# A change to a kernel

A Trainium2 kernel in raw Bass. Each change is traced through the code before it is run; then its result is given, and at the end why.

## The inputs

From the reference program:

~~~python
D_MODEL = 1024
BATCH = 1
SEQ = 1024
DEPTH = 1
DEC_BATCH = 8
DEC_SEQ = 16
PAST_LEN = 512
CHUNK = 64
LEFT_CHUNKS = 8
BAND_CHUNKS = LEFT_CHUNKS + 1
HEAD_DIM = 64
N_HEADS_A = 8
N_HEADS_B = 8
D_A = N_HEADS_A * HEAD_DIM
D_B = N_HEADS_B * HEAD_DIM
D_MIX = D_A + D_B
N_IDX_HEADS = 8
IDX_DIM = 32
TOPK_MAX = 256
MAX_REL = 128
N_REL = 2 * MAX_REL + 1
D_FF = 2816
ROPE_THETA = 10000.0
EPS = 1e-6
Q_BLOCK = 128
PROJ_SIZES = (D_A, D_A, D_A, D_B, D_B, D_B, N_IDX_HEADS * IDX_DIM, IDX_DIM, N_IDX_HEADS)
D_IN = sum(PROJ_SIZES)
kernel_name = "hybrid_chunk_band_dsa_streaming_step"
_drawn_inputs = setup_inputs
def setup_inputs(seed: int = 0) -> dict:
    key = jax.random.key(seed)
    ks = jax.random.split(key, 20)
    f32 = jnp.float32
    nrm = lambda k, shape, scale: jax.random.normal(k, shape, f32) * scale
    a_len = min(LEFT_CHUNKS * CHUNK, PAST_LEN)
    return {
        "x_prompt": nrm(ks[0], (BATCH, SEQ, D_MODEL), 1.0),
        "x_sample": nrm(ks[1], (DEC_BATCH, DEC_SEQ, D_MODEL), 1.0),
        "cache_a_k": nrm(ks[2], (DEPTH, DEC_BATCH, a_len, N_HEADS_A, HEAD_DIM), 1.0),
        "cache_a_v": nrm(ks[3], (DEPTH, DEC_BATCH, a_len, N_HEADS_A, HEAD_DIM), 1.0),
        "cache_b_k": nrm(ks[4], (DEPTH, DEC_BATCH, PAST_LEN, N_HEADS_B, HEAD_DIM), 1.0),
        "cache_b_v": nrm(ks[5], (DEPTH, DEC_BATCH, PAST_LEN, N_HEADS_B, HEAD_DIM), 1.0),
        "cache_idx_k": nrm(ks[6], (DEPTH, DEC_BATCH, PAST_LEN, IDX_DIM), 1.0),
        "ffn1_norm": 1.0 + nrm(ks[7], (DEPTH, D_MODEL), 0.01),
        "ffn1_w_gate": nrm(ks[8], (DEPTH, D_MODEL, D_FF), D_MODEL ** -0.5),
        "ffn1_w_up": nrm(ks[9], (DEPTH, D_MODEL, D_FF), D_MODEL ** -0.5),
        "ffn1_w_down": nrm(ks[10], (DEPTH, D_FF, D_MODEL), D_FF ** -0.5),
        "mix_norm": 1.0 + nrm(ks[11], (DEPTH, D_MODEL), 0.01),
        "w_in": nrm(ks[12], (DEPTH, D_MODEL, D_IN), D_MODEL ** -0.5),
        "rel_bias": nrm(ks[13], (DEPTH, N_HEADS_A, N_REL), 0.1),
        "w_out": nrm(ks[14], (DEPTH, D_MIX, D_MODEL), D_MIX ** -0.5),
        "ffn2_norm": 1.0 + nrm(ks[15], (DEPTH, D_MODEL), 0.01),
        "ffn2_w_gate": nrm(ks[16], (DEPTH, D_MODEL, D_FF), D_MODEL ** -0.5),
        "ffn2_w_up": nrm(ks[17], (DEPTH, D_MODEL, D_FF), D_MODEL ** -0.5),
        "ffn2_w_down": nrm(ks[18], (DEPTH, D_FF, D_MODEL), D_FF ** -0.5),
        "final_norm": 1.0 + nrm(ks[19], (D_MODEL,), 0.01),
    }
def setup_inputs(seed=0):
    import zlib
    import numpy as np
    out = dict(_drawn_inputs(seed))
    spreads = {}
    factors = {'ffn1_norm': 6.085,
     'mix_norm': 4.82,
     'rel_bias': 8.0,
     'ffn2_norm': 37.512,
     'final_norm': 32.196,
     'cache_a_k': 7.082,
     'cache_a_v': 8.0,
     'cache_b_v': 2.819}
    for name, (base, spread) in spreads.items():
        noise = np.random.default_rng([zlib.crc32(name.encode()), seed]).standard_normal(out[name].shape)
        drawn = base * np.exp(spread * noise) if base else spread * noise
        out[name] = __import__('jax').numpy.asarray(drawn.astype(out[name].dtype))
    for name, factor in factors.items():
        out[name] = (out[name] * factor).astype(out[name].dtype)
    return out
~~~

## The kernel

This version passes the check below. Parts that the changes do not touch are left out, as marked.

~~~python
from contextlib import ExitStack
import numpy as np
import concourse.bass as bass
from concourse import mybir
F32 = mybir.dt.float32
F32R = mybir.dt.float32r
BF16 = mybir.dt.bfloat16
ALU = mybir.AluOpType
ACT = mybir.ActivationFunctionType
AX = mybir.AxisListType
P = 128
D = 1024
KT = D // P
SEQ, DEC_B, DEC_S, PAST = 1024, 8, 16, 512
NP = SEQ // P
# ... lines 16 to 26 left out
IH, ID = 8, 32
TOPK = 256
SEL_S = min(TOPK, (PAST + DEC_S) // 4)
# ... lines 30 to 33 left out
N_IDX = IH * ID + ID + IH
# ... lines 35 to 51 left out
class TileNorm:
    SLOTS = NT + 5
    def __init__(self, nc, ctx, tag, at, st, x_sb, xT, ident, g_dram, y=None):
        self.x_sb, self.xT, self.ident, self.g_dram, self.st, self.y = x_sb, xT, ident, g_dram, st, y
        place = Plan(nc, tag, at)
        self.xn = place("xn", [P, 2, D], F32)
        self.g_bc = place("g", [P, D], F32)
        self.junk = place("junk", [P, D], F32)
        sem = lambda n: ctx.enter_context(nc.semaphore(f"{tag}_{n}"))
# ... lines 61 to 145 left out
def ffn_phase(nc, tag, at_selb, at, x_sb, xT, st, ident, load_x, g_dram, wg, wu, wd, g_next, prefetch, store):
# ... lines 147 to 150 left out
    with ExitStack() as ctx:
        sem = lambda n: ctx.enter_context(nc.semaphore(f"{tag}_{n}"))
# ... lines 153 to 166 left out
        after = TileNorm(nc, ctx, tag + "b", raws.at, st, x_sb, xT, ident, g_next, y)
# ... lines 168 to 171 left out
        py = [ctx.enter_context(nc.psum_tensor(f"{tag}_py{i}", [P, 512], F32)) for i in range(3)]
# ... lines 173 to 266 left out
                dve.wait_ge(s_hh, n)
                dve.tensor_tensor(h_lo[:, f, cs], silu[:, k % 2, :], h_hi[:, f, cs].bitcast(F32), ALU.subtract).then_inc(s_h, 1)
        def dve_step(dve, i, more):
            dve_hidden(dve, i, 0)
            if more:
                dve_gate_up_lo(dve, i + 1, 0)
            dve_hidden(dve, i, 1)
            if more:
                dve_gate_up_lo(dve, i + 1, 1)
            for t in range(NT if more else TileNorm.SLOTS):
                if not more:
                    after.dve_lo(dve, t, pgu)
                for k in range(2 * t, 2 * t + 2) if t < NT else ():
                    xs = x_sb[:, t, (k % 2) * 512:(k % 2 + 1) * 512]
                    dve.wait_ge(s_y, NY * i + NY + k + 1)
                    dve.scalar_tensor_tensor(xs, py[k % 3][:], 0.5, xs, ALU.mult, ALU.add).then_inc(s_acc, 1)
                if not more:
                    after.dve(dve, t, x_done)
            if more:
                dve_down_lo(dve, i + 1)
        @block.vector
        def _(dve):
            dve.sem_inc(s_free, 2)
            dve.sem_inc(s_h, 2)
            dve.sem_inc(s_acc, 3)
            if load_x:
                for t in range(TileNorm.SLOTS):
                    first.dve_lo(dve, t, pgu)
                    first.dve(dve, t, x_loaded)
            dve_gate_up_lo(dve, 0, 0)
            dve_gate_up_lo(dve, 0, 1)
            dve_down_lo(dve, 0)
            with dve.Fori(0, FSTEPS - 1) as i:
                dve_step(dve, i, True)
            dve_step(dve, FSTEPS - 1, False)
        def pe_step(pe, i, more=True):
            for f in range(2):
                pe.wait_ge(s_gu, 2 * i + f + 1)
                for c in range(NCH):
                    k = NCH * f + c
                    cs = slice(c * CW, (c + 1) * CW)
                    pe.wait_ge(s_free, 2 * NCH * i + k + 1)
                    for w, out in ((sp_g, pg), (sp_u, pu)):
                        for kt in range(KT):
                            last = three_pass(pe, out[k % 2][:, 0:CW], (w[0][f][:, kt, :], w[1][f][:, kt, :]),
                                              (xT_hi[:, kt, cs], xT_lo[:, kt, cs]), kt == 0, kt == KT - 1)
                    last.then_inc(s_gud, 1)
            pe.wait_ge(s_dn, i + 1)
            for k in range(NY):
                t, half = k // 2, k % 2
                ts, hs = slice(t * P, (t + 1) * P), slice(half * 512, (half + 1) * 512)
                if k % (2 * CH) == 0:
                    pe.wait_ge(s_h, 2 * NCH * i + NCH + t // CH + 3)
                pe.wait_ge(s_acc, NY * i + k + 1)
                for f in range(2):
                    last = three_pass(pe, py[k % 3][:], (h_hi[:, f, ts], h_lo[:, f, ts]),
                                      (sp_d[0][:, f, hs], sp_d[1][:, f, hs]), f == 0, f == 1)
                last.then_inc(s_y, 1)
                if not more and half:
                    if t == 3:
                        pe.wait_ge(s_free, 2 + 2 * NCH * FSTEPS)
                    after.pe(pe, t, pgu)
            if not more:
                for t in range(NT, TileNorm.SLOTS):
                    after.pe(pe, t, pgu)
        @block.tensor
        def _(pe):
            pe.sem_inc(s_y, NY)
            if load_x:
                for t in range(TileNorm.SLOTS):
                    first.pe(pe, t, pgu)
                first.done(pe)
# ... lines 339 to 346 stand in the diff
IC = 4 * ID
SELB_AT = [P * t * (t + 1) // 2 for t in range(NP + 1)]
def rel_rows(dve, rb, ur, s, n0):
    dve.tensor_copy(ur[:, 0:4 * P], rb[:, 2 * MAXREL:2 * MAXREL + 1].broadcast_to([H, 4 * P])).then_inc(s, 1)
    dve.wait_ge(s, n0 + 1)
    dve.tensor_copy(ur[:, 4 * P - 1:6 * P - 1], rb[:, 2 * MAXREL:0:-1]).then_inc(s, 1)
    dve.tensor_copy(ur[:, 6 * P - 1:6 * P], rb[:, 0:1]).then_inc(s, 1)
def wi_phase(nc, at_x, at, x_sb, xT, ident, selb, late_acc, raw, s_raw, w_in, rel_bias, urel, cos, sin, cache_idx, x_mid, proj, idx_p, idx_s):
    tag = "w"
    xT_hi, xT_lo = xT
    w_v = w_in.rearrange("a (k p) n -> p (a k) n", p=P)
    proj_v = proj.rearrange("(t p) n -> p t n", p=P)
    with ExitStack() as ctx:
        sem = lambda n: ctx.enter_context(nc.semaphore(f"{tag}_{n}"))
        keep = Plan(nc, tag, at)
        keep.at += KT * N_IDX * 4
        w_hi = [keep(f"w_hi{i}", [P, KT, w], F32R) for i, w in enumerate((N_IDX, WC))]
        w_lo = [keep(f"w_lo{i}", [P, KT, w], F32R) for i, w in enumerate((N_IDX, WC))]
        stage = [keep(f"stage{i}", [P, NT, WC], F32) for i in range(2)]
        idx = keep("idx", [P, NT, N_IDX], F32)
        cs_t = keep("cos", [P, NT, HD // 2], F32)
        sn_t = keep("sin", [P, NT, HD // 2], F32)
        rx = Plan(nc, tag, keep.at)("rx", [P, 2, NT * WC // 2], F32)
        kc = keep("kc", [P, PAST // P, DEC_B, ID], F32)
        kcT = [keep(f"kcT{g}", [P, KS], F32) for g in range(2)]
        ksum = keep("ksum", [P, 2, P], F32)
        rb = keep("rb", [H, 2 * MAXREL + 1], F32)
        ur = keep("ur", [H, 6 * P], F32)
        kspread = keep("kspread", [P, DEC_B, ID], F32)
        ix = Plan(nc, tag, at_x)
        acc = [None, ix("acc1", [P, SEQ], F32)]
        acc[0] = ix("acc0", [P, SEQ], F32)
        qi4 = ix("qi4", [P, IH, 4, ID], F32R)
        own = ix("own", [P, DEC_B], F32)
        m8 = ix("m8", [P, 3, 8], F32)
        acc_s = ix("acc_s", [P, KS + 4], F32)
        kiT = ix("kiT", [P, SEQ], F32R)
        rx_i = Plan(nc, tag, at_x)("rx_i", [P, 2, NT * 9 * ID // 2], F32)
        spread = Plan(nc, tag, at_x)("spread", [P, IH, DEC_B, ID], F32)
        bdq = [Plan(nc, tag, ix.at + 4 * g * IH * P)(f"bdq{g}", [P, IH, P], F32) for g in range(2)]
        qiT = [ix(f"qiT{i}", [P, IH, P], F32R) for i in range(2)]
        ki4 = Plan(nc, tag, ix.at + 4 * SEQ)("ki4", [P, NP, 4, ID], F32R)
        relu = ix("relu", [P, 2, SEQ], F32)
        assert ix.at <= at_x + NT * D * 4
        assert keep.at <= at_end(0)
        pw = [ctx.enter_context(nc.psum_tensor(f"{tag}_pw{i}", [P, 512], F32)) for i in range(3)]
        ps = [ctx.enter_context(nc.psum_tensor(f"{tag}_ps{i}", [P, D], F32)) for i in range(2)]
        s_whi, s_wlo = sem("w_hi"), sem("w_split")
        s_grp, s_ev = sem("group_done"), sem("group_read")
        s_rot = sem("rope_step")
        s_rdy = [sem(f"stage_ready{i}") for i in range(2)]
        s_put = [sem(f"stage_stored{i}") for i in range(2)]
        s_xst = sem("x_stored")
        s_tab = sem("tables_loaded")
        s_kc = sem("cached_keys_loaded")
        s_iout = sem("idx_keys_stored")
        s_ich = sem("idx_step")
        s_rel, s_ur = sem("rel_bias_moved"), sem("ur_step")
        s_own = sem("own_mask")
        s_idx = sem("idx_rows_ready")
        s_pf, s_pd = sem("pair_filled"), sem("pair_read")
        s_rlf = sem("relu_read")
        s_q4 = sem("queries_expanded")
        s_sel = sem("selection_step")
        s_acc = sem("scores_step")
        TILES = list(range(TOPK // P, NP))
        PAIRS = [TILES[i:i + 2] for i in range(0, len(TILES), 2)]
        unit_of, n_units = {}, 0
        def take(key):
            nonlocal n_units
            unit_of[key] = n_units
            n_units += 1
        for key in ["keys", "bdq0", "bdq1", "kc", "kn"] + [("s", h) for h in range(IH)]:
            take(key)
        for t in TILES:
            take(("q", t))
            for h in range(IH):
                take((t, h))
        after_group = {}
# ... lines 426 to 435 stand in the diff
            return (c - 1) * WC
        block = ctx.enter_context(nc.Block())
        @block.sync
        def _(sp):
            sp.dma_start(rb[:], rel_bias[0]).then_inc(s_rel, 16)
            sp.dma_start(cs_t[:], cos.rearrange("(t p) f -> p t f", p=P)).then_inc(s_tab, 16)
            sp.dma_start(sn_t[:], sin.rearrange("(t p) f -> p t f", p=P)).then_inc(s_tab, 16)
            sp.dma_start(x_mid.rearrange("(t p) d -> p t d", p=P), x_sb[:]).then_inc(s_xst, 16)
            sp.wait_ge(s_ur, 3)
            sp.dma_start(urel, ur[:]).then_inc(s_rel, 16)
            for kt in range(PAST // P):
                sp.dma_start(kc[:, kt, :, :], cache_idx[0].rearrange("b (k p) d -> p k b d", p=P)[:, kt]).then_inc(s_kc, 16)
            sp.wait_ge(s_wlo, 1)
            sp.dma_start(raw[:, :, 0:WC], w_v[:, :, 0:WC]).then_inc(s_raw, 16)
            sp.wait_ge(s_idx, 1)
            sp.dma_start(idx_p.rearrange("a b (t p) d -> p (a b t) d", p=P), idx[:, 0:NP, IH * ID:IH * ID + ID]).then_inc(s_iout, 16)
            sp.dma_start(idx_s.rearrange("a b s d -> (a b s) d"), idx[:, NP, IH * ID:IH * ID + ID]).then_inc(s_iout, 16)
            with sp.Fori(1, NCHUNK) as c:
                sp.wait_ge(s_wlo, c + 1)
                sp.dma_start(raw[:, :, 0:WC], w_v[:, :, bass.ds(c * WC, WC)]).then_inc(s_raw, 16)
            sp.wait_ge(s_iout, 32)
            sp.wait_ge(s_xst, 16)
        def act_hi(act, c, slot, w):
            act.wait_ge(s_raw, 16 * c + 16)
            if not (isinstance(c, int) and c < 2):
                act.wait_ge(s_grp, NT * c - NT)
            act.activation(w_hi[slot][:, :, 0:w], raw[:, :, 0:w], ACT.Copy).then_inc(s_whi, 1)
        def act_unit(act, key, dst, src_cols, func, scale):
            u = unit_of[key]
            act.wait_ge(s_pf, u + 1)
            act.activation(dst, ps[u % 2][:, 0:src_cols] if len(dst.shape) == 2 else
                           ps[u % 2][:, 0:src_cols].rearrange("p (h c) -> p h c", c=P), func, scale=scale).then_inc(s_pd, 1)
        def act_index(act, key):
            if key == "keys":
                act_unit(act, key, kiT[:], SEQ, ACT.Copy, 1.0)
            elif key in ("bdq0", "bdq1"):
                act_unit(act, key, bdq[int(key[3])][:], D, ACT.Copy, 1.0)
            elif key == "kc":
                u = unit_of[key]
                act.wait_ge(s_pf, u + 1)
                for g in range(2):
                    i = act.activation(kcT[g][:, 0:PAST], ps[u % 2][:, g * PAST:(g + 1) * PAST], ACT.Copy)
                i.then_inc(s_pd, 1)
            elif key == "kn":
                act_unit(act, key, ksum[:], 2 * P, ACT.Copy, 1.0)
            elif key[0] == "q":
                n = tile_no[key[1]]
                if n >= 2:
                    act.wait_ge(s_pf, unit_of[(TILES[n - 2], IH - 1)] + 1)
                act_unit(act, key, qiT[n % 2][:], D, ACT.Copy, 1.0)
            else:
                r = relu_of[key]
                w = KS if key[0] == "s" else P * (key[0] + 1)
                if r >= 2:
                    act.wait_ge(s_rlf, r - 1)
                act_unit(act, key, relu[:, r % 2, 0:w], w, ACT.Relu, 1.0 / 16)
        def act_evac(act, c, slot, k):
            if not (isinstance(k, int) and k == 0):
                act.wait_ge(s_put[slot], 16 * k)
            for t in range(NT):
                act.wait_ge(s_grp, NT * c + t + 1)
                act.activation(stage[slot][:, t, :], pw[t % 3][:, 0:WC], ACT.Copy).then_inc(s_ev, 1)
                for key in after_group.get(NT * c - NT + t, ()) if isinstance(c, int) else ():
                    act_index(act, key)
        def act_step(act, i, last=False):
            act_hi(act, 2 * i + 2, 0, WC)
            act_evac(act, 2 * i + 1, 1, i)
            if not last:
                act_hi(act, 2 * i + 3, 1, WC)
            act_evac(act, 2 * i + 2, 0, i)
        @block.scalar
        def _(act):
            act_hi(act, 0, 0, N_IDX)
            for t in range(NT):
                act.wait_ge(s_grp, t + 1)
                act.activation(idx[:, t, :], pw[t % 3][:, 0:N_IDX], ACT.Copy).then_inc(s_ev, 1)
                if t == 2:
                    act_hi(act, 1, 1, WC)
            for i in range(3):
                act_step(act, i)
            with act.Fori(3, 5) as i:
                act_step(act, i)
            act_step(act, 5, True)
        def pool_lo(pool, c, slot, w):
            pool.wait_ge(s_whi, c + 1)
            pool.tensor_tensor(w_lo[slot][:, :, 0:w], raw[:, :, 0:w], w_hi[slot][:, :, 0:w].bitcast(F32), ALU.subtract).then_inc(s_wlo, 1)
        def rotate(eng, x, tmp, cosv, sinv, s, n0):
            half = x.shape[3] // 2
            x1, x2 = x[:, :, :, 0:half], x[:, :, :, half:2 * half]
            a, b = (tmp[:, q, 0:x.shape[1] * x.shape[2] * half].rearrange("p (t h f) -> p t h f", t=x.shape[1], h=x.shape[2]) for q in range(2))
            cb = cosv.unsqueeze(2).broadcast_to([P, x.shape[1], x.shape[2], half])
            sb_ = sinv.unsqueeze(2).broadcast_to([P, x.shape[1], x.shape[2], half])
            eng.tensor_tensor(a, x1, sb_, ALU.mult)
            eng.tensor_tensor(b, x2, sb_, ALU.mult).then_inc(s, 1)
            eng.wait_ge(s, n0 + 1)
            eng.tensor_tensor(x1, x1, cb, ALU.mult)
            eng.tensor_tensor(x2, x2, cb, ALU.mult).then_inc(s, 1)
            eng.wait_ge(s, n0 + 2)
            eng.tensor_tensor(x1, x1, b, ALU.subtract)
            return eng.tensor_tensor(x2, x2, a, ALU.add)
        def pool_chunk(pool, c, slot, k, rope, n_rope):
            pool.wait_ge(s_ev, NT * (c + 1))
            if rope:
                x = stage[slot][:].rearrange("p t (h f) -> p t h f", f=HD)
                rotate(pool, x, rx, cs_t[:], sn_t[:], s_rot, n_rope).then_inc(s_rdy[slot], 1)
                pool.wait_ge(s_rdy[slot], k)
            dst = proj_v[:, :, bass.ds((c - 1) * WC, WC)] if not isinstance(c, int) else proj_v[:, :, (c - 1) * WC:c * WC]
            pool.dma_start(dst, stage[slot][:]).then_inc(s_put[slot], 16)
        def pool_step(pool, i, rope=False, n=0, last=False):
            pool_lo(pool, 2 * i + 2, 0, WC)
            pool_chunk(pool, 2 * i + 1, 1, n + 1, rope, 4 * n)
            if not last:
                pool_lo(pool, 2 * i + 3, 1, WC)
# ... lines 549 to 562 stand in the diff
            pool_step(pool, 2)
            pool_step(pool, 3, True, 0)
            pool_step(pool, 4, True, 1)
            pool_step(pool, 5, last=True)
            for i in range(2):
                pool.wait_ge(s_put[i], 16 * NCHUNK // 2)
        def dve_expand_q(dve, t):
            n = tile_no[t]
            q = idx[:, t, 0:IH * ID].rearrange("p (h f) -> p h f", f=ID)
            if n:
                dve.wait_ge(s_pf, unit_of[("q", TILES[n - 1])] + 1)
            dve.tensor_copy(qi4[:, :, 0, :], q).then_inc(s_ich, 1)
            dve.tensor_copy(qi4[:, :, 1, :], q).then_inc(s_ich, 1)
            dve.wait_ge(s_ich, 20 + 4 * n + 1)
            hi = qi4[:, :, 0, :].bitcast(F32)
            dve.tensor_tensor(qi4[:, :, 2, :], q, hi, ALU.subtract).then_inc(s_ich, 1)
            dve.tensor_tensor(qi4[:, :, 3, :], q, hi, ALU.subtract).then_inc(s_ich, 1)
            dve.wait_ge(s_ich, 20 + 4 * n + 4)
            dve.sem_inc(s_q4, 1)
        n_acc = [0]
        def dve_scores(dve, a, t_idx, keys, n):
            for h in range(IH):
                r = relu_of[(keys, h)]
                w = idx[:, t_idx, IH * ID + ID + h:IH * ID + ID + h + 1]
                dve.wait_ge(s_pd, relu_unit[r] + 1)
                if h == 0:
                    i = dve.tensor_scalar(a[:, 0:n], relu[:, r % 2, 0:n], w, None, ALU.mult)
                else:
                    dve.wait_ge(s_acc, n_acc[0])
                    i = dve.scalar_tensor_tensor(a[:, 0:n], relu[:, r % 2, 0:n], w, a[:, 0:n], ALU.mult, ALU.add)
                i.then_inc(s_acc, 1)
                n_acc[0] += 1
                dve.wait_ge(s_acc, n_acc[0])
                dve.sem_inc(s_rlf, 1)
        relu_unit = {relu_of[k]: unit_of[k] for k in relu_of}
        n_sel = [0]
        def dve_select(dve, parts, rounds):
            n = len(parts)
            base = n_sel[0]
            for i in range(rounds):
                for q, (a, w) in enumerate(parts):
                    if i:
                        dve.wait_ge(s_sel, base + 2 * n * i - n + q + 1)
                    dve.max(m8[:, q, :], a[:, 0:w]).then_inc(s_sel, 1)
                for q, (a, w) in enumerate(parts):
                    dve.wait_ge(s_sel, base + 2 * n * i + q + 1)
                    dve.match_replace(out=a[:, 0:w], in_to_replace=m8[:, q, :], in_values=a[:, 0:w], imm_value=GONE).then_inc(s_sel, 1)
            n_sel[0] = base + 2 * n * rounds
# ... lines 611 to 619 stand in the diff
            dve.wait_ge(s_ev, NT)
            x = idx[:, :, 0:9 * ID].rearrange("p t (h f) -> p t h f", f=ID)
            rotate(dve, x, rx_i, cs_t[:, :, 0:HD // 2:2], sn_t[:, :, 0:HD // 2:2], s_ich, 0).then_inc(s_ich, 1)
            dve.wait_ge(s_ich, 3)
            dve.sem_inc(s_idx, 1)
            k = idx[:, 0:NP, IH * ID:IH * ID + ID]
            dve.tensor_copy(ki4[:, :, 0, :], k).then_inc(s_ich, 1)
            dve.tensor_copy(ki4[:, :, 2, :], k).then_inc(s_ich, 1)
            dve.wait_ge(s_ich, 5)
            for q in (1, 3):
                dve.tensor_tensor(ki4[:, :, q, :], k, ki4[:, :, 0, :].bitcast(F32), ALU.subtract).then_inc(s_ich, 1)
            dve.wait_ge(s_own, 3)
            q = idx[:, NP, 0:IH * ID].rearrange("p (h f) -> p h f", f=ID)
            dve.tensor_tensor(spread[:].rearrange("p h b f -> p h (b f)").rearrange("p h (b f) -> p h b f", b=DEC_B),
                              q.unsqueeze(2).broadcast_to([P, IH, DEC_B, ID]),
                              own[:].unsqueeze(1).unsqueeze(3).broadcast_to([P, IH, DEC_B, ID]), ALU.mult).then_inc(s_ich, 1)
            dve.tensor_tensor(kspread[:], idx[:, NP, IH * ID:IH * ID + ID].unsqueeze(1).broadcast_to([P, DEC_B, ID]),
                              own[:].unsqueeze(2).broadcast_to([P, DEC_B, ID]), ALU.mult).then_inc(s_ich, 1)
            few = SELB_AT[TOPK // P]
            dve.memset(selb[:, 0:few], 0.0).then_inc(s_ich, 1)
            dve.wait_ge(s_ich, 10)
            for t in range(TOPK // P):
                e = SELB_AT[t + 1]
                dve.memset(selb[0:CHUNK, e - CHUNK:e], NEG).then_inc(s_ich, 1)
            for _ in range(20 - 12):
                dve.sem_inc(s_ich, 1)
            dve.wait_ge(s_ich, 20)
            dve_expand_q(dve, TILES[0])
            dve.wait_ge(s_pd, unit_of["kn"] + 1)
            for g in range(2):
                dve.tensor_reduce(out=kcT[g][:, PAST:KS], in_=ksum[:, g, :].rearrange("p (b q) -> p q b", b=DEC_B),
                                  axis=AX.X, op=ALU.add).then_inc(s_own, 1)
            dve_scores(dve, acc_s, NP, "s", KS)
            dve.memset(acc_s[:, KS:KS + 4], FIRST).then_inc(s_acc, 1)
            n_acc[0] += 1
            def selected(t, a, w):
                dve.tensor_scalar(selb[:, SELB_AT[t]:SELB_AT[t] + w], a[:, 0:w], GONE, NEG, ALU.not_equal, ALU.mult).then_inc(s_acc, 1)
                n_acc[0] += 1
            for pair in PAIRS:
                a_of = [acc[0], late_acc] if pair is PAIRS[-1] else acc
                for q, t in enumerate(pair):
                    if t + 1 in tile_no:
                        dve_expand_q(dve, t + 1)
                    dve.wait_ge(s_acc, n_acc[0])
                    dve_scores(dve, a_of[q], t, t, P * (t + 1))
                    dve.wait_ge(s_acc, n_acc[0])
# ... lines 666 to 676 stand in the diff
                    dve_select(dve, [(acc_s, KS + 4)], (SEL_S + 4) // 8)
                    selected(NP, acc_s, KS)
        def pe_chunk(pe, c, slot, w):
            pe.wait_ge(s_wlo, c + 1)
            for t in range(NT):
                if not (isinstance(c, int) and c == 0 and t < 3):
                    pe.wait_ge(s_ev, NT * c + t - 2)
                ts = slice(t * P, (t + 1) * P)
                for kt in range(KT):
                    last = three_pass(pe, pw[t % 3][:, 0:w], (xT_hi[:, kt, ts], xT_lo[:, kt, ts]),
                                      (w_hi[slot][:, kt, 0:w], w_lo[slot][:, kt, 0:w]), kt == 0, kt == KT - 1)
                last.then_inc(s_grp, 1)
                for key in after_group.get(NT * c - NT + t, ()) if isinstance(c, int) else ():
                    pe_index(pe, key)
        def pe_index(pe, key):
            u = unit_of[key]
            out = ps[u % 2]
            if u >= 2:
                pe.wait_ge(s_pd, u - 1)
            turn = lambda at, src: pe.transpose(out[:, at:at + P], src, ident[:])
            if key == "keys":
                pe.wait_ge(s_ich, 7)
                for t in range(NP):
                    last = turn(t * P, ki4[:, t, :, :].rearrange("p c f -> p (c f)").bitcast(F32))
            elif key in ("bdq0", "bdq1"):
                pe.wait_ge(s_ich, 9)
                g = int(key[3])
                for h in range(IH):
                    last = turn(h * P, spread[:, h, 4 * g:4 * g + 4, :].rearrange("p b f -> p (b f)"))
            elif key == "kc":
                pe.wait_ge(s_kc, 16 * PAST // P)
                for g in range(2):
                    for kt in range(PAST // P):
                        last = turn(g * PAST + kt * P, kc[:, kt, 4 * g:4 * g + 4, :].rearrange("p b f -> p (b f)"))
            elif key == "kn":
                for g in range(2):
                    last = turn(g * P, kspread[:, 4 * g:4 * g + 4, :].rearrange("p b f -> p (b f)"))
            elif key[0] == "q":
                pe.wait_ge(s_q4, tile_no[key[1]] + 1)
                for h in range(IH):
                    last = turn(h * P, qi4[:, h, :, :].rearrange("p c f -> p (c f)").bitcast(F32))
            elif key[0] == "s":
                if key[1] == 0:
                    pe.wait_ge(s_own, 5)
                for k0, k1 in ((0, PAST), (PAST, KS)):
                    for g in range(2):
                        last = pe.matmul(out[:, k0:k1], bdq[g][:, key[1], :], kcT[g][:, k0:k1], start=g == 0, stop=g == 1)
            else:
                t, h = key
                if h == 0:
                    pe.wait_ge(s_pd, unit_of[("q", t)] + 1)
                for k0 in range(0, P * (t + 1), 512):
                    k1 = min(k0 + 512, P * (t + 1))
                    last = pe.matmul(out[:, k0:k1], qiT[tile_no[t] % 2][:, h, :], kiT[:, k0:k1], start=True, stop=True)
            last.then_inc(s_pf, 1)
        def pe_step(pe, i):
            pe_chunk(pe, 2 * i + 1, 1, WC)
            pe_chunk(pe, 2 * i + 2, 0, WC)
        @block.tensor
        def _(pe):
            pe_chunk(pe, 0, 0, N_IDX)
            for i in range(3):
                pe_step(pe, i)
            with pe.Fori(3, 5) as i:
                pe_step(pe, i)
            pe_step(pe, 5)
FAR = BAND - 2 * MAXREL
NEAR = BAND - FAR
def attn_plan():
    heads = [(x, t, h) for x in range(2) for t in range(NP) for h in range(H)]
    tiles = [(x, t) for x in range(2) for t in range(NP)]
    plan = [("prep", 0, 0), ("score", 0), ("score", 1)]
    for g, (x, t, h) in enumerate(heads):
# ... lines 750 to 761 left out
def sample_plan(n):
    plan = [("keys", 0), ("keys", 1), ("score", 0)]
    for s in range(n):
# ... lines 765 to 769 left out
        if s + 2 < n:
            plan.append(("keys", s + 2))
# ... lines 772 to 777 left out
def attn_phase(nc, at, ident, selb, acc, proj, urel, caches, oT_hi, oT_lo, outs):
    tag = "t"
    proj_v = proj.rearrange("(t p) n -> p t n", p=P)
    FW = H * HD
    with ExitStack() as ctx:
        sem = lambda n: ctx.enter_context(nc.semaphore(f"{tag}_{n}"))
# ... lines 784 to 807 left out
        kc = [smp(f"kc{i}", [P, PAST // P, FW], F32) for i in range(2)]
# ... lines 809 to 844 left out
        for g, (x, t, h) in enumerate(heads):
# ... lines 846 to 851 left out
        for e, s, _, _ in splan:
            if e in ("keys", "turn"):
                (kunits if e == "keys" else punits)[s] = list(range(u0, u0 + (HT if e == "keys" else 2)))
                u0 += HT if e == "keys" else 2
# ... lines 856 to 891 left out
        def _(sp):
# ... lines 893 to 920 left out
                    sp.dma_start(srow[:, x, j, :], proj_v[:, NP, x * N_QKV + (1 - j) * FW:x * N_QKV + (2 - j) * FW]).then_inc(s_sr, 16)
            def cached_keys(s):
                x, b = items[s]
                if s >= 2:
                    sp.wait_ge(s_t, kunits[s - 2][-1] + 1)
                sp.dma_start(kc[s % 2][:], caches[x][0][0, b].rearrange("(k p) h d -> p k (h d)", p=P)).then_inc(s_kc[s % 2], 16)
            def cached_values(s):
                x, b = items[s]
                if s >= 2:
                    sp.wait_ge(s_o, NH + s - 1)
                sp.dma_start(vc[s % 2][:], caches[x][1][0, b].rearrange("(k p) h d -> p k (h d)", p=P)).then_inc(s_vc[s % 2], 16)
                r = SEQ + b * DEC_S
                sp.dma_start(vn[s % 2][:], proj[r:r + DEC_S, x * N_QKV + 2 * FW:x * N_QKV + 3 * FW]).then_inc(s_vc[s % 2], 16)
            cached_keys(0)
            for s in range(len(items)):
                if s + 1 < len(items):
                    cached_keys(s + 1)
                cached_values(s)
            sp.wait_ge(s_out, 16 * len(outs))
        @block.gpsimd
        def _(pool):
            pool.memset(flip[:], 0.0).then_inc(s_flip, 1)
            pool.memset(flip_s[:], 0.0).then_inc(s_flip, 1)
            pool.wait_ge(s_flip, 2)
            pool.affine_select(out=flip[:], in_=flip[:], compare_op=ALU.not_equal, fill=1.0, base=1 - P,
                               pattern=[[1, P]], channel_multiplier=1).then_inc(s_flip, 1)
            pool.affine_select(out=flip_s[:], in_=flip_s[:], compare_op=ALU.not_equal, fill=1.0, base=1 - DEC_S,
                               pattern=[[-DEC_S, H], [1, DEC_S]], channel_multiplier=1).then_inc(s_flip, 1)
            pool.memset(qT[:], 0.0).then_inc(s_zero, 1)
            for i in range(2):
                pool.wait_ge(s_be[i], 1)
            pool.tensor_copy(bias[:, :, 0:FAR], bias[:, :, FAR:FAR + 1].broadcast_to([P, H, FAR])).then_inc(s_far, 1)
            pool.wait_ge(s_far, 1)
            pool.memset(bias[CHUNK:P, :, 0:CHUNK], NEG).then_inc(s_far, 1)
            pool.wait_ge(s_o, NH)
            pool.wait_ge(s_mf, misc[("o", 1, NP - 1)] + 1)
            for i in range(2):
                pool.memset(bd[i][:], 0.0).then_inc(s_zero, 1)
            pool.memset(rep[:], 0.0).then_inc(s_rep, 1)
            pool.wait_ge(s_rep, 1)
            pool.affine_select(out=rep[:], in_=rep[:], compare_op=ALU.not_equal, fill=1.0, base=0,
                               pattern=[[-DEC_S, DEC_B], [0, H], [-1, DEC_S]], channel_multiplier=1).then_inc(s_rep, 1)
            for s, (x, b) in enumerate(items):
                bs = slice(b * DEC_S, (b + 1) * DEC_S)
                pool.wait_ge(s_ma, misc[("sq", x)] + 1)
                if s >= 2:
                    pool.wait_ge(s_s, NH + s - 1)
                else:
                    pool.wait_ge(s_zero, 3)
                bv = bd[s % 2][:].rearrange("p (f c) -> p f c", c=5 * DEC_S * 2)
                for j, (dst, src) in enumerate(((kTs[s % 2][:, :, PAST:KS], snT[:, x, 0, :, bs]),
                                                (bv[0:HD, :, 0:DEC_S], snT[0:HD, x, 1, :, bs]),
                                                (bv[HD:P, :, DEC_S:2 * DEC_S], snT[HD:P, x, 1, :, bs]))):
                    pool.tensor_copy(dst, src).then_inc(s_bd, 1)
                    pool.wait_ge(s_bd, 3 * s + j + 1)
        def diag(r):
            a = pm[r * HD:(r + 1) * HD, 0:DEC_S]
            return bass.AP(a.tensor, a.offset + r * DEC_S, [list(a.ap[0]), [P + 2 * DEC_S, HT], [1, DEC_S]])
        def dve_out(dve, key, n):
            dve.reciprocal(rec[:, n % 2, :], sums[:, n % 2, :]).then_inc(s_rc, 1)
            dve.wait_ge(s_rc, n + 1)
            if n >= 2:
                dve.wait_ge(s_mf, misc[("o",) + tiles_of[n - 2]] + 1)
            dve.tensor_tensor(osb[:, n % 2, :].rearrange("p (h d) -> p h d", d=HD), po[:].rearrange("p (h d) -> p h d", d=HD),
                              rec[:, n % 2, :].unsqueeze(2).broadcast_to([P, H, HD]), ALU.mult).then_inc(s_os, 1)
        tiles_of = [(x, t) for x in range(2) for t in range(NP)]
        @block.vector
        def _(dve):
            dve.wait_ge(s_flipped, 1)
            dve.tensor_copy(bias[:, 0:H // 2, FAR:BAND], ps[0][:].rearrange("p (h c) -> p h c", c=NEAR)).then_inc(s_be[0], 1)
            dve.wait_ge(s_be[0], 1)
            dve.wait_ge(s_be[1], 1)
# ... lines 993 to 999 stand in the diff
                if n_sel[0]:
                    dve.wait_ge(s_sel, n_sel[0])
                if j == 0:
                    dve.max(m8[:], a).then_inc(s_sel, 1)
                else:
                    dve.match_replace(out=a, in_to_replace=m8[:], in_values=a, imm_value=GONE).then_inc(s_sel, 1)
                n_sel[0] += 1
                if (i, j) == (TOPK // 8 - 1, 1):
                    dve.wait_ge(s_sel, n_sel[0])
                    dve.tensor_scalar(selb[:, SELB_AT[NP - 1]:SELB_AT[NP]], a, GONE, NEG, ALU.not_equal, ALU.mult).then_inc(s_sel, 1)
                    n_sel[0] += 1
            todo = sum(blocks_of(x, t)[1] for x, t, h in heads[:heads.index((1, NP - 1, 0))])
            done, n_halves = 0, len(halves)
            for e in plan:
                if e[0] == "score":
                    g = e[1]
                    x, t, h = heads[g]
                    n = P * blocks_of(x, t)[1]
                    if (x, t, h) == (1, NP - 1, 0):
                        assert not halves
                        dve.wait_ge(s_sel, n_sel[0])
                    if (x, t, h) == (0, 2, 0):
                        dve.wait_ge(s_far, 2)
                    dve.wait_ge(s_s, g + 1)
                    if g >= 3:
                        dve.wait_ge(s_t, units[g - 3][-1][0] + 1)
                    if g >= 4:
                        dve.wait_ge(s_p, g - 3)
                    b = bias[:, h, BAND - n:BAND] if x == 0 else selb[:, SELB_AT[t]:SELB_AT[t] + n]
                    dve.tensor_tensor_reduce(out=sc_of(g, 0, n), in0=ps[g % 2][:, 0:n], in1=b, scale=1.0, scalar=GONE,
                                             op0=ALU.add, op1=ALU.max, accum_out=small[:, 0, g % 4:g % 4 + 1]).then_inc(s_mx, 1)
                    dve.wait_ge(s_mx, g + 1)
                    dve.tensor_scalar(small[:, 1, g % 4:g % 4 + 1], small[:, 0, g % 4:g % 4 + 1], -1.0, None, ALU.mult).then_inc(s_sc, 1)
                    done += n // P
                    while halves and (n_halves - len(halves) + 1) * todo <= n_halves * done:
                        select_half()
                elif e[0] == "turn":
                    for u, b0, nb in units[e[1]]:
                        if u % 2:
                            dve.wait_ge(s_t, u + 1)
                            if e[1] >= 2:
                                dve.wait_ge(s_o, e[1] - 1)
                            dve.tensor_copy(pT[:, e[1] % 2, b0 * P:(b0 + nb) * P], pt[1][:, 0:nb * P]).then_inc(s_pt[1], 1)
                elif e[0] == "value" and heads[e[1]][2] == H - 1:
                    n = e[1] // H
                    dve.wait_ge(s_o, e[1] + 1)
                    dve_out(dve, None, n)
                elif e[0] == "out":
                    m = misc[("o",) + e[1:]]
                    ts = slice(e[2] * P, (e[2] + 1) * P)
                    dve.wait_ge(s_ma, m + 1)
                    fs = slice(e[1] * HT, (e[1] + 1) * HT)
                    dve.tensor_tensor(oT_lo[:, fs, ts], pm[:].rearrange("p (f c) -> p f c", c=P),
                                      oT_hi[:, fs, ts].bitcast(F32), ALU.subtract).then_inc(s_ml, 1)
            dve.wait_ge(s_flipped, 3)
            dve.tensor_copy(bias_s[:, FAR:KS], ps[0][:, 0:KS - FAR]).then_inc(s_be[0], 1)
            dve.wait_ge(s_be[0], 2)
            dve.tensor_copy(bias_s[:, 0:FAR], bias_s[:, FAR:FAR + 1].broadcast_to([P, FAR])).then_inc(s_mask, 1)
            dve.wait_ge(s_mask, 2)
            for e, s, x, b in splan:
                g, n = NH + s, NTT + s
                if e == "keys":
                    for f, u in enumerate(kunits[s]):
                        if u % 2:
                            dve.wait_ge(s_t, u + 1)
                            dve.tensor_copy(kTs[s % 2][:, f, 0:PAST], pt[1][:]).then_inc(s_pt[1], 1)
                elif e == "score":
                    dve.wait_ge(s_s, g + 1)
                    if x == 0:
                        dve.wait_ge(s_t, (units[NH - 3 + s][-1][0] if s < 3 else punits[s - 3][-1]) + 1)
                        dve.tensor_tensor_reduce(out=in_halves(sc_of(g, 0, KS)), in0=both_halves(g), in1=in_halves(bias_s[:]), scale=1.0, scalar=GONE,
# ... lines 1071 to 1075 left out
                elif e == "turn":
                    for j, u in enumerate(punits[s]):
# ... lines 1078 to 1104 left out
        def _(act):
# ... lines 1106 to 1147 left out
            for e, s, x, b in splan:
                g = NH + s
                if e == "keys":
                    for f, u in enumerate(kunits[s]):
# ... lines 1152 to 1160 left out
                elif e == "turn":
                    for j, u in enumerate(punits[s]):
# ... lines 1163 to 1189 left out
        def _(pe):
# ... lines 1191 to 1252 left out
            for e, s, x, b in splan:
                g = NH + s
                if e == "keys":
                    pe.wait_ge(s_kc[s % 2], 16 * (s // 2 + 1))
                    for f, u in enumerate(kunits[s]):
                        pe_turn(pe, u, [(pt[u % 2][:, k * P:(k + 1) * P], kc[s % 2][:, k, f * P:(f + 1) * P]) for k in range(PAST // P)])
# ... lines 1259 to 1293 left out
def wo_phase(nc, at, x_sb, x_mid, w_out, T, st, ident, g_next):
    tag = "o"
    w_v = w_out.rearrange("a (k p) n -> p (a k) n", p=P)
    with ExitStack() as ctx:
        sem = lambda n: ctx.enter_context(nc.semaphore(f"{tag}_{n}"))
# ... lines 1299 to 1302 left out
        after = TileNorm(nc, ctx, tag + "b", at_end(4 * D * 4), st, x_sb, T, ident, g_next)
        assert keep.at <= at_end(4 * D * 4)
        py = [ctx.enter_context(nc.psum_tensor(f"{tag}_py{i}", [P, 512], F32)) for i in range(4)]
# ... lines 1306 to 1369 left out
def run_phases(nc, outer, i, o):
# ... lines 1371 to 1379 left out
    wi_raw = Plan(nc, "r", at)("wi_raw", [P, KT, N_IDX], F32)
# ... lines 1381 to 1401 left out
    def load_wi(sp):
        sp.dma_start(wi_raw[:], i["w_in"].rearrange("a (k p) n -> p (a k) n", p=P)[:, :, IDX_AT:IDX_AT + N_IDX]).then_inc(s_raw, 16)
# ... lines 1404 to 1407 left out
    FW = H * HD
# ... lines 1409 to 1452 left out
~~~

## The check

Each version is built for the chip and then run in the instruction-level simulator with its race detector on. The run must end, and the outputs must be finite and agree with the reference within bounds. A version can fail by a data race, a semaphore race, a deadlock, NaN or inf, wrong values, a read of memory that it has not written, or a refusal by the build. The simulator fills memory that was never written with NaN and refuses most reads of bytes that still belong to an earlier tile.

## Change 1, to the kernel above

~~~diff
--- before.py
+++ after.py
@@ -339,8 +339,7 @@
             with pe.Fori(0, FSTEPS - 1) as i:
                 pe_step(pe, i)
             pe_step(pe, FSTEPS - 1, False)
-KEYS_AT, PAIRS_AT = 5, (13, 42, 90)
-EARLY = 1
+KEYS_AT, PAIRS_AT = 4, (8, 47, 90)
 WC = 256
 NCHUNK = 2 * N_QKV // WC
 IDX_AT = 2 * N_QKV
@@ -426,10 +425,10 @@
         def place(n, keys, each):
             for j, key in enumerate(keys):
                 after_group.setdefault(n + j // each, []).append(key)
-        place(KEYS_AT, ["keys", "bdq0", "bdq1", "kc", "kn"], 2)
-        place(KEYS_AT + 4, [("s", h) for h in range(IH)], 2)
+        place(KEYS_AT, ["keys", "bdq0", "bdq1", "kc", "kn"], 5)
+        place(KEYS_AT + 1, [("s", h) for h in range(IH)], 4)
         for at_group, pair in zip(PAIRS_AT, PAIRS):
-            place(at_group, [k for t in pair for k in [("q", t)] + [(t, h) for h in range(IH)]], 2)
+            place(at_group, [k for t in pair for k in [("q", t)] + [(t, h) for h in range(IH)]], 4)
         relu_of = {k: n for n, k in enumerate(k for k in sorted(unit_of, key=unit_of.get) if isinstance(k, tuple) and k[0] != "q")}
         tile_no = {t: n for n, t in enumerate(TILES)}
         def col(c):
@@ -549,14 +548,14 @@
             pool_chunk(pool, 2 * i + 2, 0, n + 1, rope, 4 * n + 2)
         @block.gpsimd
         def _(pool):
+            pool.wait_ge(s_wlo, 1)
+            pool_lo(pool, 1, 1, WC)
             pool.wait_ge(s_xst, 16)
             pool.memset(own[:], 1.0).then_inc(s_own, 1)
             for n, (m, b0, st_) in enumerate(((1, 0, -DEC_S), (-1, DEC_S - 1, DEC_S))):
                 pool.wait_ge(s_own, n + 1)
                 pool.affine_select(out=own[:], in_=own[:], compare_op=ALU.is_ge, fill=0.0, base=b0,
                                    pattern=[[st_, DEC_B]], channel_multiplier=m).then_inc(s_own, 1)
-            pool.wait_ge(s_wlo, 1)
-            pool_lo(pool, 1, 1, WC)
             pool.wait_ge(s_tab, 32)
             with pool.Fori(0, 2) as i:
                 pool_step(pool, i)
@@ -611,9 +610,9 @@
             dve.wait_ge(s_sel, n_sel[0])
         @block.vector
         def _(dve):
+            pool_lo(dve, 0, 0, N_IDX)
             dve.wait_ge(s_rel, 16)
             rel_rows(dve, rb, ur, s_ur, 0)
-            pool_lo(dve, 0, 0, N_IDX)
             dve.wait_ge(s_rel, 32)
             dve.wait_ge(s_xst, 16)
             dve.wait_ge(s_tab, 32)
@@ -666,11 +665,8 @@
                     dve.memset(a_of[q][0:CHUNK, P * (t + 1) - CHUNK:P * (t + 1)], UNSEEN).then_inc(s_acc, 1)
                     n_acc[0] += 1
                 dve.wait_ge(s_acc, n_acc[0])
-                whole = list(enumerate(pair))
-                if pair is PAIRS[-1]:
-                    dve_select(dve, [(a_of[q], P * (t + 1)) for q, t in whole], EARLY)
-                    whole = whole[:1]
-                dve_select(dve, [(a_of[q], P * (t + 1)) for q, t in whole], TOPK // 8 - EARLY * (pair is PAIRS[-1]))
+                whole = [(q, t) for q, t in enumerate(pair) if t != TILES[-1]]
+                dve_select(dve, [(a_of[q], P * (t + 1)) for q, t in whole], TOPK // 8)
                 for q, t in whole:
                     selected(t, a_of[q], P * (t + 1))
                 if pair is PAIRS[0]:
@@ -993,7 +989,7 @@
             dve.memset(bias[0:CHUNK, :, BAND - CHUNK:BAND], NEG).then_inc(s_mask, 1)
             dve.wait_ge(s_mask, 1)
             n_sel = [0]
-            halves = [(i, j) for i in range(EARLY, TOPK // 8) for j in range(2)]
+            halves = [(i, j) for i in range(TOPK // 8) for j in range(2)]
             def select_half():
                 i, j = halves.pop(0)
                 a = acc[:]
~~~

### Trace

1. Hunks in the diff's order.
 - Constants: `EARLY` goes, `KEYS_AT` becomes 4, `PAIRS_AT` becomes `(8, 47, 90)`. These are indices into `after_group`.
 - `place`: 5 keys, 4 sample heads and 4 pair keys per group. PE and Activation bursts on `ps[0..1]`, `s_pf` and `s_pd`.
 - Pool: `pool_lo(pool, 1, 1, WC)` moves ahead of `s_xst` and the `own` mask. It touches `w_lo[1]`, `raw`, `s_wlo`, `s_own`.
 - DVE: `pool_lo(dve, 0, 0, N_IDX)` moves ahead of `rel_rows`. It touches `w_lo[0]`, `ur`, `s_ur`, `s_rel`.
 - Last pair: tile 7 gets no selection round here and tile 6 gets all 32. It touches `m8`, `s_sel`, `late_acc`.
 - Attention phase: `halves` starts at round 0, on `acc`, `m8` and `s_sel`.

2. Are all placed groups visited? The lookup is `NT * c - NT + t` for integer `c`, with NT = 9. NCHUNK = 3072/256 = 12. Python steps 0 to 2 run chunks 1 to 6, groups 0 to 53. The `Fori(3, 5)` covers chunks 7 to 10, groups 54 to 89, with no lookup. Step 5 runs chunks 11 and 12, groups 90 to 107. The new placement is group 4 (five keys), groups 5 and 6 (four heads each), 8 to 12 (18 keys as 4+4+4+4+2), 47 to 51, and 90 to 94. None falls in 54 to 89 or in chunk 0's negative range, so every unit is both issued and evacuated.

3. Unit order. `take` numbers keys, bdq0, bdq1, kc, kn as 0 to 4, heads as 5 to 12, then tile 2's query as 13 and its heads as 14 to 21. Placement lists append in that same sequence and no groups overlap, so `s_pf` and `s_pd` still count units in order on each engine.

4. Can a burst close a cycle between PE and Activation? In group 4, units 0 and 1 need no `s_pd`; unit 2 waits `s_pd >= 1`, unit 3 waits 2, unit 4 waits 3. Activation reaches unit 0 after evacuating group 4, and PE's `last.then_inc(s_grp, 1)` precedes its `pe_index`. So each wait is on an earlier unit already enabled. At unit 21, the same line asks for 20, evacuated from the same `ps[1]` by unit 19. Both engines walk the same list.

5. Does the DVE complete the cycle instead? Activation on relu r >= 2 waits `s_rlf >= r - 1`, and the DVE increments it after scoring `relu_unit`. For heads 0 and 1, r = 0 and 1 need nothing; r = 2 needs head 0 scored, enabled by `s_pd >= 6`. Tile 3's query needs `s_q4 >= 2`, given by `dve_expand_q(dve, t + 1)` before tile 2 is scored. That expansion waits for the query transpose of tile 2, unit 13, already issued. In the middle case, group 47 may sit waiting while the first pair is selected; selection waits only on `s_sel` and `s_acc`, both the DVE's own. A stall is possible there, not a cycle.

6. Start-up with group 4 this early. PE's keys need `s_ich >= 7`. The DVE gets there after `s_rel 32`, `s_xst 16`, `s_tab 32` and `s_ev >= 9`. Chunk 0's evacuation includes `act_hi(act, 1, 1, WC)`, needing `s_raw >= 32`; SP gives that after `s_ur >= 3` and `s_wlo >= 1`. The DVE now increments `s_wlo` first, on `s_whi >= 1`, from the preloaded `raw`; then `rel_rows` waits only `s_rel 16` and its own step. Next, `act_hi(act, 2, 0, WC)` needs `s_raw >= 48`, which SP sends after `s_idx >= 1` and `s_wlo >= 2`. `s_idx` follows the rotation and needs no index unit; `s_wlo` 2 is Pool's moved line. Everything has a forward source.

7. Does the moved Pool line delay `s_own` into a cycle? Pool waits `s_wlo >= 1`, then `s_whi >= 2` from chunk 0's third group. Neither depends on `own`. The DVE's `dve.wait_ge(s_own, 3)` is met later. Increments 4 and 5 of `s_own` come from the DVE after that wait, so values 1 to 3 have Pool as sole source. On `s_wlo`, the DVE's increment is awaited by Pool before its own, so no mixed count arises.

8. Pool formerly wrote `w_lo[1]` after the `x_mid` store finished. Could it overlap `x_sb`, still being read? `keep` lays out `w_hi0`, `w_hi1`, `w_lo0`, `w_lo1`, two stages, then `idx`. Activation writes `w_hi` and `idx`, and the DVE writes `w_lo[0]`, with no `s_xst` wait in either version. `w_lo[1]`, 8 KiB per partition, lies between `w_lo0` and the stages, while `x_sb` is 36 KiB of its own starting at `at_x`. It cannot fit in that gap. `own` does live at `at_x`, and its memset still follows `pool.wait_ge(s_xst, 16)`. The overlap question is answered by the layout.

9. Is `raw` reused too early? Chunk 1's load waits `s_wlo >= 1`, after the DVE's read; chunk 2's waits `s_wlo >= 2`, after Pool's read, which itself followed Activation's `s_whi`. Each buffer reader is behind the increment.

10. Aliases under the denser schedule. `ki4` sits in `relu` slot 1; r = 1 is written on `s_pf >= 7`, after the key transposes. `bdq0` shares `qiT[0]`, written for tile 2 on `s_pf >= 14`, after all sample matmuls; the TensorE page of the Trainium skill says matmuls finish in program order. `spread` shares `acc1` and `acc0`; the first score into them follows `s_pd >= 15`, well past bdq1.

11. Last pair selection. `whole` is `[(0, 6)]`, n = 1. Round 0 has no wait for max; match_replace waits base + 1; round 1's max waits base + 2; round 31's max waits base + 62 and its replace base + 63. The final wait on `n_sel[0]` is base + 64, and `selected` follows. The earlier pairs keep both tiles, since neither is `TILES[-1]`, with n = 2: round 1, q = 0 waits base + 3, which is the first replace.

12. Tile 7. Its scores and UNSEEN memset finish under `dve.wait_ge(s_acc, n_acc[0])`. The attention phase then runs 64 halves, (0,0) to (31,1), so 256 values are removed, as 1 + 31 rounds did. The first half is j = 0 and writes `m8` by max before any match_replace reads it; later halves wait `s_sel` on `n_sel[0]`. The mask is made at (31, 1), where i equals TOPK // 8 - 1.

13. Do all 64 halves run before `assert not halves`? The loop condition for the last is 64·todo <= 64·done, met when `done == todo`, at the head just before (1, 7, 0). Scores come in order, so the list is empty. How `late_acc` reaches `acc` and where it sits are left out; its first write shifts from group 94 to 92, still within chunk 11.

14. `EARLY` has no remaining use in the printed lines. No operand is of a new kind, and no storage grows.

15. Weighing: nothing found fails. The riskiest new access is Pool's early write of `w_lo[1]` before `s_xst`, closed by its place in `keep` between buffers already written without that wait; the residual doubt is the unseen home of `late_acc`. The forecast is that the version passes.

Verdict before the run: it passes the check (chance of passing: 90 in 100).

### Result

The version passed the check.

## Why change 1 passed

A near version deadlocked:

~~~text
DeadlockException: Deadlock detected!
simulate(): machine quiescent with 44 timeline(s) still parked — deadlock:
  core 0 I-2545: parked on SemWait { wait: SyncWait { sync_type: semaphore, id: 163, ant_name: Some("w_relu_read"), wait_mode: sem_ge_imm, wait_value: Some(53), wait_reg: None }, receive_overhead_ns: 4 }
  core 0 I-2697: parked on SemWait { wait: SyncWait { sync_type: semaphore, id: 146, ant_name: Some("w_group_read"), wait_mode: sem_ge_imm, wait_value: Some(108), wait_reg: None }, receive_overhead_ns: 8 }
[cut]
~~~

From that version to this one:

~~~diff
--- before.py
+++ after.py
@@ -340,5 +340,5 @@
                 pe_step(pe, i)
             pe_step(pe, FSTEPS - 1, False)
-KEYS_AT, PAIRS_AT = 4, (8, 47, 86)
+KEYS_AT, PAIRS_AT = 4, (8, 47, 90)
 WC = 256
 NCHUNK = 2 * N_QKV // WC
~~~

The easiest place to break is `PAIRS_AT` against the loop. `after_group.get(NT * c - NT + t, ())` is consulted only `if isinstance(c, int)`. With NT = 9, Python steps cover groups 0 to 53 and 90 to 107. `Fori(3, 5)` covers 54 to 89 without a lookup. Here `KEYS_AT, PAIRS_AT = 4, (8, 47, 90)`, with four pair keys per group, puts the pairs in 8 to 12, 47 to 51 and 90 to 94, so every unit is issued and evacuated. This rule is in the code.

The near version's 86 spread the last 18 keys over 86 to 90. Groups 86 to 89, holding 16 keys, were silently dropped. Group 90 kept only `(7, 6)` and `(7, 7)`. For `(7, 6)`, r = 8 + 40 + 6 = 54, so Activation runs `act.wait_ge(s_rlf, r - 1)`, value 53: exactly the parked `w_relu_read` wait. The DVE's increments stop at 40, because the units for tile 6 never come.

The other parked wait, `w_group_read` at 108, is likely Pool's `pool.wait_ge(s_ev, NT * (c + 1))` with c = 11: Activation stops after evacuating chunk 11's first group. The message does not name the engine. Changing 86 to 90 removes the cause.

The trace in hindsight. The forecast was right. Step 2 decided it: it checked each new group against the 54 to 89 hole that caught the near version. Step 13 is false in "shifts from group 94 to 92": `(7, 0)` is the eleventh key, so with two per group it stood in 90 + 5 = 95. It still lies in chunk 11. Step 8 is false in "`own` does live at `at_x`": `ix` places acc1, acc0 and qi4 first, so `own` comes after them; the wait on `s_xst` still matters. Step 8's start of `x_sb` at `at_x` and step 13's in-order scores rest on left-out lines. The pass settles the open doubts on `late_acc` and `assert not halves` for the check only; a chip was not run.

To carry over. When work is attached to group indices that only the unrolled steps look up, compute the last index of each batch as well as the first, at the new batch size, and check that none lands in the rolled loop's range.
